# A change to a kernel

A Trainium2 kernel in raw Bass. Each change is traced through the code before it is run; then its result is given, and at the end why.

## The inputs

From the reference program:

~~~python
D_MODEL = 1024
BATCH = 1
SEQ = 512
DEPTH = 2
BLOCK_Q = 128
EPS = 1e-6
NEG_INF = -1e30
ROPE_THETA = 10000.0
MLA_HEADS = 8
MLA_Q_RANK = 256
MLA_KV_RANK = 128
MLA_NOPE = 64
MLA_ROPE = 32
MLA_QK = MLA_NOPE + MLA_ROPE
MLA_V = 64
SB_HEADS = 8
SB_DIM = 64
SB_WIDTH = SB_HEADS * SB_DIM
FOX_HEADS = 16
FOX_DIM = 64
FOX_WIDTH = FOX_HEADS * FOX_DIM
D_FF = ((8 * D_MODEL // 3 + 255) // 256) * 256
EVEN_IN = MLA_Q_RANK + MLA_KV_RANK + MLA_ROPE + 3 * SB_WIDTH
EVEN_OUT = MLA_HEADS * MLA_V + SB_WIDTH
ODD_IN = 3 * FOX_WIDTH + FOX_HEADS
ODD_OUT = FOX_WIDTH
DEPTH_2 = 1
N_MEM = 256
MLSTM_HEADS = 4
MLSTM_HEAD_DIM = D_MODEL // MLSTM_HEADS
MLSTM_DIM = MLSTM_HEADS * MLSTM_HEAD_DIM
MLSTM_CHUNK = 128
CONV_WIDTH = 4
SGU_GROUPS = 8
SGU_GROUP_DIM = D_MODEL // SGU_GROUPS
SGU_DIM = SGU_GROUPS * SGU_GROUP_DIM
SGU_CHUNK = 128
N_BRANCH = 2
IN_WIDTHS = (2 * MLSTM_DIM, MLSTM_DIM, MLSTM_DIM, MLSTM_HEADS, MLSTM_HEADS, SGU_DIM, SGU_DIM, N_BRANCH * D_MODEL)
def setup_inputs(seed=0):
    out = dict(first_inputs(seed))
    for name, value in second_inputs(seed + 1).items():
        if name != "x":
            out[name + "_2"] = value
    return out
def setup_inputs(seed=0):
    import zlib
    import numpy as np
    out = dict(_drawn_inputs(seed))
    spreads = {}
    factors = {'l0_mla_q_a_norm': 3.482,
     'l0_mla_q_norm': 2.677,
     'l0_mla_k_norm': 2.927,
     'norm_mix_g_2': 4.083,
     'b_gate_2': 8.0,
     'conv_b_2': 35.214,
     'mh_norm_g_2': 8.0,
     'sgu_norm_g_2': 5.923,
     'b_s_2': 5.2,
     'norm_x_g_2': 8.0,
     'norm_mem_g_2': 8.0,
     'norm_moe_g_2': 3.078,
     'b_rg_2': 29.988,
     'b_re_2': 19.912,
     'norm_f_g_2': 7.947}
    for name, (base, spread) in spreads.items():
        noise = np.random.default_rng([zlib.crc32(name.encode()), seed]).standard_normal(out[name].shape)
        drawn = base * np.exp(spread * noise) if base else spread * noise
        out[name] = __import__('jax').numpy.asarray(drawn.astype(out[name].dtype))
    for name, factor in factors.items():
        out[name] = (out[name] * factor).astype(out[name].dtype)
    return out
~~~

## The kernel

This version passes the check below. Parts that the changes do not touch are left out, as marked.

~~~python
from contextlib import ExitStack
import numpy as np
import concourse.bass as bass
from concourse import mybir
F32 = mybir.dt.float32
I32 = mybir.dt.int32
F32R = mybir.dt.float32r
U32 = mybir.dt.uint32
ALU = mybir.AluOpType
ACT = mybir.ActivationFunctionType
AX = mybir.AxisListType.X
P = 128
S = 512
NT = S // P
D = 1024
KD = D // P
# ... lines 17 to 20 left out
SLOT = 4096
NS = 3
PIECE = 2048
# ... lines 24 to 28 left out
QK = NOPE + RO
MH = 8
# ... lines 31 to 41 left out
G8 = 8
NE = 32
# ... lines 44 to 50 stand in the diff
        self.h, self.l, self.high_f = high, low, high.bitcast(F32)
    def __getitem__(self, at):
        return Pair(self.h[at], self.l[at])
class Chain:
    def __init__(self, eng, sem):
        self.eng, self.sem, self.n = eng, sem, 0
    def mark(self, ins):
        self.n += 1
        ins.then_inc(self.sem, 1)
# ... lines 60 to 68 left out
def kernel_body(nc, I, out):
# ... lines 70 to 72 left out
    def sb(name, shape, dt=F32):
        return ctx.enter_context(nc.sbuf_tensor(name, shape, dt))
    def sem(name):
        return ctx.enter_context(nc.semaphore(name))
    with ctx:
        def sb_twice(name, shape):
            plain = sb(name, shape)
            at = nc.sbuf_base - 4 * int(np.prod(shape[1:]))
            return plain, nc.alloc_sbuf_tensor_at(name + "_parts", shape, F32R, offset=at)
        ident = sb("ident", [P, P])
# ... lines 83 to 85 left out
        rank1 = sb("rank1", [P, P])
# ... lines 87 to 90 left out
        eidx = sb("eidx", [P, NE])
# ... lines 92 to 114 left out
        actT, actR = sb_twice("actT", [P, KD, S])
# ... lines 116 to 120 left out
        def area(base, off, *shape, dt=F32):
            n = int(np.prod(shape))
            assert base + off + n <= free, (off, n, free - base)
            at = (base + off, n, dt == F32R)
            if at not in placed:
                placed[at] = nc.alloc_sbuf_tensor_at(f"area{len(placed)}", [P, n], dt, offset=arena + 4 * (base + off))
            v = placed[at][:, :]
            if len(shape) == 2:
                v = v.rearrange("p (a b) -> p a b", b=shape[1])
            if len(shape) == 3:
                v = v.rearrange("p (a b c) -> p a b c", b=shape[1], c=shape[2])
            return v
# ... lines 133 to 139 left out
        def moe(off, *shape):
            return area(NS * SLOT + NMB * 2 * MP, off, *shape)
        ps = ctx.enter_context(nc.psum_tensor("ps", [P, NBANK, BANK], F32))
# ... lines 143 to 169 left out
        s_pt, s_pe = sem("s_pt"), sem("s_pe")
# ... lines 171 to 179 stand in the diff
        q_ms, q_mr, q_dg, q_mt, q_mh = (sem(n) for n in ("q_ms", "q_mr", "q_dg", "q_mt", "q_mh"))
        l_ws, l_me = sem("l_ws"), sem("l_me")
        b_sc, b_t1, b_sp, b_m1, b_w, b_m2 = (sem(n) for n in ("b_sc", "b_t1", "b_sp", "b_m1", "b_w", "b_m2"))
# ... lines 183 to 196 stand in the diff
            counts[s.name] = b + n
# ... lines 198 to 206 left out
        class Weights:
            def __init__(self, loads, kt, n, runs, last=True):
# ... lines 209 to 217 left out
                for i, (k0, k1) in enumerate(self.cuts):
                    b = len(pieces) % 2
                    used = (mm, self.m0 + runs) if last and i == len(self.cuts) - 1 else (pu, use(pu, 1) + 1)
# ... lines 221 to 223 left out
            def product(self, pe, operands, dst, free, need=None, mid=None):
                for i, (k0, k1) in enumerate(self.cuts):
                    pe.wait_ge(w_lo, self.at + i + 1)
# ... lines 227 to 244 left out
        def high(eng, p):
# ... lines 246 to 251 left out
            else:
                eng.activation(w.h, raw, ACT.Copy).then_inc(w_hi, 1)
        def low(dve, p):
            raw, _, w, _ = pieces[p]
            dve.wait_ge(w_hi, p + 1)
            dve.tensor_tensor(w.l, raw, w.high_f, ALU.subtract).then_inc(w_lo, 1)
# ... lines 258 to 288 left out
        class Groups:
# ... lines 290 to 302 left out
            def wait_free(self, eng, g):
                if self.held[g]:
                    other, at = self.held[g]
                    if other.freed[at][0]:
                        eng.wait_ge(*other.freed[at])
# ... lines 308 to 313 left out
        class Norm:
# ... lines 315 to 322 left out
            def chunk_act(self, act, k):
# ... lines 324 to 327 left out
                act.activation(low_x.h[:, k, :], xT[:, k, :], ACT.Copy, scale=self.g(k)).then_inc(n_hi, 1)
# ... lines 329 to 368 left out
        def norm_stage(src, dst, gain, tiles, buf, early=None):
# ... lines 370 to 474 left out
        def take_act(act, src, dst, scale=1.0):
# ... lines 476 to 478 left out
        def plain_stage(jobs, gr, norm, norm_job, norm_g, split, meet=True):
            order = [job for job, _, _, _ in jobs]
# ... lines 481 to 518 left out
        def out_stage(src, wts, gain, row=True, before=None, ready=None):
# ... lines 520 to 526 left out
            first = jobs[0].w.at
# ... lines 528 to 578 left out
        def product_stage(oT, need, first, wts, gain, row=True):
# ... lines 580 to 608 left out
        def ffn(norm, before, wg, wu, wd, gain, row=True):
# ... lines 610 to 618 left out
            for c0, c1 in runs:
# ... lines 620 to 628 left out
                for h in range(2):
                    for a, b in ((k0, mid), (mid, k1)):
                        jobs.append((Cols(gr, g, gu[:, a - k0:, :], S,
                                          [(kpc(wd[a * P:b * P, h * 512:h * 512 + 512]), 0)], kt=b - a,
                                          more=b < k1, past=a > k0), "down" if b == k1 else "more", (h, a)))
# ... lines 634 to 720 left out
        class Attention:
# ... lines 722 to 833 left out
            def dve(self, dve, ch, v):
                units, mlstm, length = self.units, self.mlstm, self.length
                last = 4 <= v < units + 4 and len(self.vb) > 1
# ... lines 837 to 1059 left out
        def angles_dve(dve, ch):
# ... lines 1061 to 1065 left out
            magic = 1.5 * 2.0 ** 23
# ... lines 1067 to 1106 left out
        if on(1):
# ... lines 1108 to 1182 left out
            def l0_act(act, ch):
# ... lines 1184 to 1225 left out
                for n in range(2 * NT):
# ... lines 1227 to 1230 left out
                    dst = head_sq[:, n % 2, 0:MH * QK] if n < NT else (
# ... lines 1232 to 1383 left out
            Pb2, PT2, T1 = work(3072, 4, 512), work(5120, 2, 512), work(6144, 4, 512)
# ... lines 1385 to 1420 left out
            def sb_copy(act, u):
                if 0 <= u < U0:
# ... lines 1423 to 1426 left out
                    act.activation(PT2[:, u % 2, 0:L], ps[:, 5, 0:L], ACT.Copy).then_inc(b_pe, 1)
# ... lines 1428 to 1435 left out
            def sb_less(dve, ch, u, scanned):
                if 0 <= u < U0:
                    p = Pb2[:, u % 4, 0:causal(u)]
                    ch.wait(scanned)
                    dve.tensor_tensor(p, sb_bank(u), p, ALU.subtract).then_inc(b_w, 1)
# ... lines 1441 to 1512 left out
        nothing = maskz[:, 0:256].rearrange("p (o c) -> p o c", o=1).to_broadcast([P, 4, 256])
# ... lines 1514 to 1520 stand in the diff
            FW = 65
            PAIR = 4 * NT * FW
            fox_qk = work(A0, KD * PAIR).rearrange("p (a w b t c) -> p a w b t c", a=KD, w=2, b=2, t=NT)
# ... lines 1524 to 1560 left out
            def fp_act(act, ch):
                n = 0
                fsp.start(act)
                for job, R, j in qk_jobs:
# ... lines 1565 to 1567 left out
                    for t in range(NT):
# ... lines 1569 to 1572 left out
                        act.activation(head_rows(R, t, j), job.src(t).rearrange("p (a b c) -> p a b c", b=2, c=64),
                                       ACT.Copy, scale=rx[:, t:t + 1]).then_inc(ea, 1)
# ... lines 1575 to 1636 left out
            def fp_po(po, ch):
# ... lines 1638 to 1640 left out
                for which, R in enumerate((FQr, FKr)):
# ... lines 1642 to 1644 left out
                    po.tensor_tensor(s_, s_, nhalf[:, :].to_broadcast([P, nn]), ALU.pow).then_inc(rsd, 1)
# ... lines 1646 to 1658 left out
            first, to = [], 2 * PIECE * (1 - len(pieces) % 2)
# ... lines 1660 to 1667 left out
        if on(5):
# ... lines 1669 to 1887 left out
            def mg_act(act, ch):
# ... lines 1889 to 1892 left out
                for j, (job, (_, kind, half, _)) in enumerate(zip(gj, spec)):
# ... lines 1894 to 1916 left out
                    for t in range(NT):
# ... lines 1918 to 1926 left out
                        else:
# ... lines 1928 to 1930 left out
                            act.activation(b, job.src(t), kind, scale=rx[:, t:t + 1]).then_inc(mida, 1)
# ... lines 1932 to 1938 left out
            def mg_dve(dve, ch):
# ... lines 1940 to 1944 left out
                def finish(n, j, t):
                    kind, half, bcol = spec[j][1:]
# ... lines 1947 to 2009 left out
            def mg_po(po, ch):
                po.wait_ge(q_rd, 1)
                ch(po.tensor_scalar(st[:, 0:16], st[:, 0:16], 1.0 / DH, EPS, ALU.mult, ALU.add))
                po.tensor_tensor(st[:, 0:16], st[:, 0:16], nhalf[:, :].to_broadcast([P, 16]), ALU.pow).then_inc(q_rt, 1)
# ... lines 2014 to 2017 left out
                po.tensor_tensor(ss[:, 0:4], ss[:, 0:4], nhalf[:, :].to_broadcast([P, 4]), ALU.pow).then_inc(q_vr, 1)
# ... lines 2019 to 2023 left out
                po.tensor_tensor(ss[:, 4:6], ss[:, 4:6], nhalf[:, :].to_broadcast([P, 2]), ALU.pow).then_inc(q_mr, 1)
# ... lines 2025 to 2028 left out
        if on(6):
# ... lines 2030 to 2058 left out
            first, to = [], 2 * PIECE * (1 - len(pieces) % 2)
# ... lines 2060 to 2066 left out
        if on(7):
            NR, NPB = 5, 4
            PB = NR * SLOT
# ... lines 2070 to 2092 stand in the diff
            ROW = early_work(1808, NT, NE)
            T32 = early_work(1936, 2 * NT, NE)
            LT = early_work(2192, S)
# ... lines 2096 to 2098 left out
            extra = early_work(2752, NE)
            before_e = early_work(2784, NE)
            shift = early_work(2816, NE)
            row0 = early_work(2848, NE)
# ... lines 2103 to 2110 stand in the diff
            gt = Groups(8, "X")
            for g in range(8):
                gt.freed[g] = norm.freed if g == 1 else (None, 0)
            m_lt, m_lg, m_as, m_rk, m_e1, m_e2 = (sem(n) for n in ("m_lt", "m_lg", "m_as", "m_rk", "m_e1", "m_e2"))
            m_xt, m_id, m_is, m_fin, m_sel = (sem(n) for n in ("m_xt", "m_id", "m_is", "m_fin", "m_sel"))
# ... lines 2116 to 2121 stand in the diff
            def first_of(dve, ch, oh, vals, m, n, tmpv):
                ch(dve.tensor_reduce(m, vals, AX, ALU.max))
                ch(dve.tensor_tensor(oh, vals, b3(m, n), ALU.is_equal))
                ch(dve.tensor_tensor(oh, oh, desc[:, NE - n:NE].rearrange("p (o c) -> p o c", o=1
                                                                          ).to_broadcast([P, NT, n]), ALU.mult))
                ch(dve.tensor_reduce(tmpv, oh, AX, ALU.max))
# ... lines 2128 to 2152 stand in the diff
                        to = ps[:, 2 + 2 * (t % 3) + c, j * P:j * P + P]
                        pe.matmul(to, low_x.h[:, 4 * c + j, t * P:t * P + P], identR[:, :], start=True, stop=False)
                        m = pe.matmul(to, low_x.l[:, 4 * c + j, t * P:t * P + P], identR[:, :], start=False, stop=True)
                m.then_inc(m_xt, 1)
            def router_pe(pe):
# ... lines 2158 to 2179 left out
                wide = P + NE
                pe.matmul(ps[:, 0, 0:wide], tri[:, :], flat, start=True, stop=False)
                for d in range(1, NT + 1):
                    m = pe.matmul(ps[:, 0, NE * d:wide], ones[:, :], flat[:, 0:wide - NE * d], start=False, stop=(d == NT))
# ... lines 2184 to 2190 stand in the diff
                                      start=(t == 0), stop=(t == NT - 1))
                    m.then_inc(m_fr, 1)
                turn_rows(pe, 0)
            def first_rows_act(act):
                for c in range(2):
                    act.wait_ge(m_fr, c + 1)
                    act.activation(XR[0][:, c * 512:c * 512 + 512], ps[:, 2 + c, :], ACT.Copy).then_inc(m_fe, 1)
            def router_act(act, ch):
                act.activation(identR[:, :], ident[:, :], ACT.Copy).then_inc(m_id, 1)
# ... lines 2200 to 2212 left out
                act.activation(s1[:, 5, :], s1[:, 5, :], ACT.Exp).then_inc(m_e2, 1)
            def router_dve(dve, ch):
                norm.sums_dve(dve, gt, 1)
# ... lines 2216 to 2222 stand in the diff
                    ch.mark(dve.scalar_tensor_tensor(out=LG[:, t, :],
# ... lines 2224 to 2229 left out
                T1 = T32[:, 0:NT, :]
# ... lines 2231 to 2242 left out
                dve.tensor_tensor(As[:, 0:NT, :], A2[:, 0:NT, :], A2[:, NT:2 * NT, :], ALU.add).then_inc(m_as, 1)
                dve.tensor_tensor(s1[:, 5, :], m2, m1, ALU.subtract).then_inc(m_e1, 1)
# ... lines 2245 to 2265 stand in the diff
                for k in range(2):
# ... lines 2267 to 2275 left out
                ch(dve.tensor_tensor(s1[:, 6, :], s1[:, 6, :], s1[:, 7, :], ALU.mult))
                ch(dve.reciprocal(gate[:, 0, :], s1[:, 6, :]))
# ... lines 2278 to 2284 stand in the diff
                                     ALU.is_lt))
                ch(dve.tensor_reduce(val[0:1, 1:1 + NOVER], h1, AX, ALU.add))
                ch(dve.tensor_scalar(val[0:1, 1:1 + NOVER], val[0:1, 1:1 + NOVER], NE - 1.0, None, ALU.min))
                dve.tensor_copy(ft[0:1, :], val[0:1, :]).then_inc(m_done, 1)
            def ex_po(po, ch):
# ... lines 2290 to 2293 left out
                po.wait_ge(zeroed, 16 * len(blocks_to_zero))
                for k in range(2):
                    for t in range(NT):
                        po.indirect_dma_start(
                            out=xs, out_offset=bass.IndirectOffsetOnAxis(ap=rowu[:, k * NT + t:k * NT + t + 1], axis=0),
                            in_=xn[:, t, :], in_offset=None).then_inc(m_sc, 16)
# ... lines 2300 to 2306 stand in the diff
                    act.wait_ge(x_use, p - NPB + 1)
                act.activation(w.h, raw, ACT.Copy).then_inc(x_hi, 1)
            def split_low(dve, p):
# ... lines 2310 to 2408 stand in the diff
                    for q in range(NOVER):
                        nest.enter_context(eng.If(n_over > q))
# ... lines 2411 to 2534 stand in the diff
            fsq = area(0, 8 * D, D)
            y = area(0, 9 * D, NT, D)
# ... lines 2537 to 2556 left out
            def fin_dve(dve, ch):
# ... lines 2558 to 2561 left out
                for t in range(NT):
                    for k in range(2):
# ... lines 2564 to 2566 left out
                        if k == 0:
                            dve.wait_ge(tr, trf + t + 1)
                            rows = ps[:, 2 * t:2 * t + 2, :]
                        else:
                            rows = y[:, t, :].rearrange("p (b c) -> p b c", b=2)
# ... lines 2572 to 2598 left out
        def run(eng, which, chain):
            ch = Chain(eng, chain)
            met = 0
            for n, st_ in enumerate(stages):
                if which == 3:
                    for at, dst, src, s in late:
                        if at == n:
                            eng.dma_start(dst, src).then_inc(s, 16)
# ... lines 2607 to 2625 left out
        def _(sp):
            def small_rows():
                for dst, src in crows[NROW:]:
                    sp.dma_start(dst, src).then_inc(c_row, 16)
# ... lines 2630 to 2632 left out
            for c, (loads, kt, n, _) in enumerate(chunks):
                if c >= NS:
                    sp.wait_ge(w_lo, chunks[c - NS][3])
                v = ring[c % NS][:, :kt * n].rearrange("p (k c) -> p k c", c=n)
                for src, c0 in loads:
                    with nc.allow_non_contiguous_dma(reason="narrow weights: gates and router"):
                        sp.dma_start(v[:, :, c0:c0 + src.shape[2]], src).then_inc(w_full[c % NS], 16)
# ... lines 2640 to 2645 left out
                if FIRST_ZERO <= c < FIRST_ZERO + len(blocks_to_zero):
                    if c == FIRST_ZERO:
                        sp.wait_ge(c_id, 1)
# ... lines 2649 to 2652 left out
            if on(7):
                def load(i, e):
# ... lines 2655 to 2666 stand in the diff
                sp.wait_ge(m_done, 1)
                sp.wait_ge(m_gt, 2)
# ... lines 2669 to 2687 stand in the diff
                for t in range(NT):
                    sp.wait_ge(xsd, last_x[1] + t + 1)
                    sp.dma_start(out[0, t * P:(t + 1) * P, :], y[:, t, :]).then_inc(out_s, 16)
            sp.wait_ge(out_s, 16 * NT)
# ... lines 2692 to 2715 left out
~~~

## The check

Each version is built for the chip and then run in the instruction-level simulator with its race detector on. The run must end, and the outputs must be finite and agree with the reference within bounds. A version can fail by a data race, a semaphore race, a deadlock, NaN or inf, wrong values, a read of memory that it has not written, or a refusal by the build. The simulator fills memory that was never written with NaN and refuses most reads of bytes that still belong to an earlier tile.

## Change 1, to the kernel above

~~~diff
--- before.py
+++ after.py
@@ -44,7 +44,9 @@
 NGR = 4
 EPG = NE // NGR
 EF = 512
-NOVER = 7
+BL = 64
+NOVER = 15
+NROWS = 3072
 START, END = 1, 7
 class Pair:
     def __init__(self, high, low):
@@ -171,9 +173,9 @@
         s_o, s_on = sem("s_o"), sem("s_on")
         s_nm, s_oh, s_ol = sem("s_nm"), sem("s_oh"), sem("s_ol")
         s_pr, s_pre = sem("s_pr"), sem("s_pre")
-        s_t1, s_sp, s_m1, s_w, s_m2 = sem("s_t1"), sem("s_sp"), sem("s_m1"), sem("s_w"), sem("s_m2")
+        s_t1 = sem("s_t1")
         out_s = sem("out_s")
-        f_ab, f_ln, f_sum, f_cum, f_ct = (sem(n) for n in ("f_ab", "f_ln", "f_sum", "f_cum", "f_ct"))
+        f_ab, f_ln, f_sum, f_cum = (sem(n) for n in ("f_ab", "f_ln", "f_sum", "f_cum"))
         i_in, i_ct = sem("i_in"), sem("i_ct")
         q_hs, q_rd, q_rt, q_hn = (sem(n) for n in ("q_hs", "q_rd", "q_rt", "q_hn"))
         q_vs, q_vr, q_vn, q_wt, q_wm, q_mix = (sem(n) for n in ("q_vs", "q_vr", "q_vn", "q_wt", "q_wm", "q_mix"))
@@ -183,14 +185,14 @@
         b_ex, b_pt, b_pe, b_o, b_on = (sem(n) for n in ("b_ex", "b_pt", "b_pe", "b_o", "b_on"))
         h_hi, h_rk, h_sq, h_rd, h_sum, h_inv = (sem(n) for n in ("h_hi", "h_rk", "h_sq", "h_rd", "h_sum", "h_inv"))
         m_gxh, m_gxl, m_gt = sem("m_gxh"), sem("m_gxl"), sem("m_gt")
-        m_si, m_hb, m_tr, m_hh, m_hl = sem("m_si"), sem("m_hb"), sem("m_tr"), sem("m_hh"), sem("m_hl")
+        m_si, m_hb, m_tr, m_hh = sem("m_si"), sem("m_hb"), sem("m_tr"), sem("m_hh")
         m_o, m_st = sem("m_o"), sem("m_st")
         x_hi, x_lo, x_use = sem("x_hi"), sem("x_lo"), sem("x_use")
         g_in = [sem(f"g_in{j}") for j in range(8)]
         g_use = sem("g_use")
         if on(7):
-            obuf = nc.dram_tensor("expert_rows", [(NE + NOVER) * P, D], F32, kind="Internal").ap()
-            xs = nc.dram_tensor("expert_inputs", [(NE + NOVER) * P, D], F32, kind="Internal").ap()
+            obuf = nc.dram_tensor("expert_rows", [NROWS, D], F32, kind="Internal").ap()
+            xs = nc.dram_tensor("expert_inputs", [NROWS, D], F32, kind="Internal").ap()
         counts = {}
         def use(s, n):
             b = counts.get(s.name, 0)
@@ -1514,7 +1516,7 @@
         FIRST_ZERO = 10
         blocks_to_zero = []
         if on(7):
-            blocks_to_zero = [(xs, n) for n in range(NE + NOVER)] + [(obuf, n) for n in range(NE, NE + NOVER)]
+            blocks_to_zero = [(xs, n) for n in range(NROWS // P)] + [(obuf, n) for n in range(NE * BL // P, NROWS // P)]
         if on(2):
             norm, split = ffn(norm, split, I["l0_w_gate"], I["l0_w_up"], I["l0_w_down"], G_A1, False)
         if on(3):
@@ -2070,23 +2072,23 @@
             EX = PB + NPB * 2 * PIECE
             def moe(off, *shape):
                 return area(EX, off, *shape)
-            def moe_parts(high, low, *shape):
-                return Pair(*(area(EX, off, *shape, dt=F32R) for off in (high, low)))
             def early_work(off, *shape):
                 return area(3 * SLOT, off, *shape)
             raws = ring + [area(0, i * SLOT, SLOT) for i in range(NS, NR)]
             XR = [moe(0, D), moe(D, D)]
             HS = moe(2048, 512)
             HB = moe(2560, 512)
-            HT = moe_parts(3072, 3584, 4, P)
+            HT = moe(3072, 4, P)
+            US = moe(3584, 512)
             OB = moe(4096, D)
-            s1 = early_work(3712, 16, NT)
+            s1 = early_work(3920, 16, NT)
             gate = rinv[:, :].rearrange("p (k t) -> p k t", k=2)
             identR = area(PB + 2 * 2 * PIECE, 0, P, dt=F32R)
             gfin = moe(0, D)
-            x_halves = actR[:, :, :].rearrange("p (b a) s -> p b (a s)", b=4)
-            XT = [Pair(*(x_halves[:, 2 * b + i, :].rearrange("p (k s) -> p k s", s=P) for i in range(2)))
-                  for b in range(2)]
+            def pair_of_blocks(v, i):
+                return v[:, 4 * i:4 * i + 4, :].rearrange("p a s -> p (a s)").rearrange(
+                    "p (b k c) -> p b k c", b=2, k=KD)
+            XT = [pair_of_blocks(actR, i) for i in range(2)]
             LG = early_work(1024, NT, NGR + NE)
             A2 = early_work(1168, 2 * NT, NE)
             As = early_work(1424, NT + 1, NE)
@@ -2103,8 +2105,9 @@
             val = early_work(2880, 16)
             hits = early_work(2912, NOVER, NE)
             xn = area(4 * SLOT, 0, NT, D)
-            chosen = early_work(3136, NT, P)
-            first_rank = early_work(3648, NT)
+            chosen = early_work(3392, NT, P)
+            chosen_by_block = early_work(3392, 2 * NT, BL)
+            first_rank = early_work(3904, NT, 2)
             rowu = sb("rowu", [P, 2 * NT], U32)
             rw = Weights([(kpc(I["w_rg_2"][0]), 0), (kpc(I["w_re_2"][0]), NGR)], KD, P, 1)
             split.w.append(rw)
@@ -2116,6 +2119,7 @@
             m_fr, m_fe = sem("m_fr"), sem("m_fe")
             m_xn, m_row, m_done, m_sc = sem("m_xn"), sem("m_row"), sem("m_done"), sem("m_sc")
             m_xr = [sem("m_xr0"), sem("m_xr1")]
+            m_gl, m_gs, m_ul, m_us, m_dn, m_hz = (sem(n) for n in ("m_gl", "m_gs", "m_ul", "m_us", "m_dn", "m_hz"))
             w_raw = w_moe + [sem(f"w_raw{i}") for i in range(NS, NR)]
             def b3(v, n):
                 return v.rearrange("p (a o) -> p a o", o=1).to_broadcast([P, v.shape[1], n])
@@ -2128,25 +2132,23 @@
                 ch(dve.tensor_tensor(oh, oh, b3(tmpv, n), ALU.is_equal))
             order = [(0, 0), (0, 1)]
             for n in range(NE):
-                order += ([(0, 2), (1, 0), (1, 1)] if n == 0 else
-                          [(n + 1, 0), (n, 2), (n + 1, 1)] if n + 1 < NE else [(n, 2)])
+                order += [(n + 1, 0), (n + 1, 1), (n, 2)] if n + 1 < NE else [(n, 2)]
             for n in range(NE, NE + NOVER):
                 order += [(n, j) for j in range(3)]
             place_of = {m: i for i, m in enumerate(order)}
-            def pieces_of(n, j):
-                i = place_of[n, j]
-                return 2 * i, 2 * i + 1
-            def used(n, j):
-                return pieces_of(n, j)[1] + 1
+            def piece(n, j, half):
+                return 4 * n + 2 * j + half
+            def rows_of(n):
+                return n // 2 if n < NE else NE // 2 + n - NE
+            def side_of(n):
+                return n % 2 if n < NE else 0
             def raw_matrix(i):
                 return raws[i % NR].rearrange("p (k c) -> p k c", c=(EF, EF, D)[order[i][1]])
             def split_of(p):
-                w = raw_matrix(p // 2)
-                kt = w.shape[1] // 2
+                w = raw_matrix(place_of[p // 4, p % 4 // 2])
                 at = 2 * PIECE * (p % NPB)
                 h = p % 2
-                return w[:, kt * h:kt * h + kt, :], Pair(*(area(PB, at + o, kt, w.shape[2], dt=F32R)
-                                                           for o in (0, PIECE)))
+                return w[:, 4 * h:4 * h + 4, :], Pair(*(area(PB, at + o, 4, EF, dt=F32R) for o in (0, PIECE)))
             def rows_pe(pe, t):
                 for c in range(2):
                     for j in range(4):
@@ -2184,7 +2186,7 @@
                 m.then_inc(m_rk, 1)
             def first_rows_pe(pe):
                 pe.wait_ge(m_xn, NT)
-                pe.wait_ge(m_sel, NT)
+                pe.wait_ge(m_sel, 1)
                 for c in range(2):
                     for t in range(NT):
                         m = pe.matmul(ps[:, 2 + c, :], chosen[:, t, :], xn[:, t, c * 512:c * 512 + 512],
@@ -2216,7 +2218,7 @@
                 dve.wait_ge(mm, rw.m0 + 1)
                 dve.tensor_copy(LT[0:NGR + NE, :], ps[0:NGR + NE, 0, :]).then_inc(m_lt, 1)
                 ch.mark(dve.memset(As[:, NT, :], 0.0))
-                ch.mark(dve.tensor_scalar(row0, eidx[:, :], float(P), -1.0, ALU.mult, ALU.add))
+                ch.mark(dve.tensor_scalar(row0, eidx[:, :], float(BL), -1.0, ALU.mult, ALU.add))
                 dve.wait_ge(m_lg, 1)
                 norm.wait_col(dve)
                 for t in range(NT):
@@ -2245,21 +2247,25 @@
                 split_low(dve, 0)
                 dve.wait_ge(m_rk, 1)
                 RK = ps[:, 0, 0:P].rearrange("p (t e) -> p t e", t=NT)
-                ch(dve.tensor_tensor(first_rank, RK[:, :, 0], As[:, 0:NT, 0], ALU.mult))
-                for t in range(NT):
-                    dve.tensor_scalar(chosen[:, t, :], rank1[:, :], first_rank[:, t:t + 1], None,
-                                      ALU.is_equal).then_inc(m_sel, 1)
+                ch(dve.tensor_tensor(first_rank, RK[:, :, 0:2], As[:, 0:NT, 0:2], ALU.mult))
+                wide = [P, 2 * NT, BL]
+                dve.tensor_tensor(chosen_by_block,
+                                  rank1[:, 0:BL].rearrange("p (o s) -> p o s", o=1).to_broadcast(wide),
+                                  first_rank.rearrange("p t b -> p (t b)").rearrange("p (a o) -> p a o", o=1
+                                                                                    ).to_broadcast(wide),
+                                  ALU.is_equal).then_inc(m_sel, 1)
                 cnt = ps[:, 0, P:P + NE]
-                ch(dve.tensor_scalar(extra, cnt, P + 0.5, None, ALU.is_gt))
-                ch(dve.scalar_tensor_tensor(out=extra, in0=cnt, scalar=2 * P + 0.5, in1=extra, op0=ALU.is_gt, op1=ALU.add))
-                ch(dve.scalar_tensor_tensor(out=extra, in0=cnt, scalar=3 * P + 0.5, in1=extra, op0=ALU.is_gt, op1=ALU.add))
+                magic = 1.5 * 2.0 ** 23
+                ch(dve.tensor_scalar(extra, cnt, 1.0 / BL, -1.0 / BL - 0.5 + 0.5 / BL, ALU.mult, ALU.add))
+                ch(dve.tensor_scalar(extra, extra, magic, magic, ALU.add, ALU.max))
+                ch(dve.tensor_scalar(extra, extra, magic, None, ALU.subtract))
                 ch(dve.tensor_tensor_scan(before_e, ones[:, 0:NE], extra, 0.0, ALU.mult, ALU.add))
                 ch.mark(dve.tensor_tensor(ROW, RK, row0.rearrange("p (o e) -> p o e", o=1).to_broadcast([P, NT, NE]),
                                           ALU.add))
                 ch(dve.tensor_tensor(shift, before_e, extra, ALU.subtract))
                 ch(dve.tensor_tensor(shift, shift, eidx[:, :], ALU.subtract))
-                ch(dve.tensor_scalar(shift, shift, float(P), float((NE - 1) * P), ALU.mult, ALU.add))
-                ch(dve.scalar_tensor_tensor(out=T1, in0=RK, scalar=P + 0.5,
+                ch(dve.tensor_scalar(shift, shift, float(BL), float((NE - 1) * BL), ALU.mult, ALU.add))
+                ch(dve.scalar_tensor_tensor(out=T1, in0=RK, scalar=BL + 0.5,
                                             in1=shift.rearrange("p (o e) -> p o e", o=1).to_broadcast([P, NT, NE]),
                                             op0=ALU.is_gt, op1=ALU.mult))
                 ch(dve.tensor_tensor(ROW, ROW, T1, ALU.add))
@@ -2278,7 +2284,6 @@
                 ch.mark(dve.tensor_tensor(gate[:, 1, :], gate[:, 0, :], s1[:, 5, :], ALU.mult))
                 h1 = hits[0:1, :, :]
                 wide = [1, NOVER, NE]
-                ch.mark(dve.memset(val[:, 8:16], 0.0))
                 ch.mark(dve.tensor_copy(val[:, 0:1], before_e[:, NE - 1:NE]))
                 ch(dve.tensor_tensor(h1, before_e[0:1, :].rearrange("p (o c) -> p o c", o=1).to_broadcast(wide),
                                      rank1[0:1, 0:NOVER].rearrange("p (q o) -> p q o", o=1).to_broadcast(wide),
@@ -2300,7 +2305,7 @@
                     po.memset(em[:, k:k + 1], 0.0).then_inc(m_is, 1)
             def split_high(act, p):
                 raw, w = split_of(p)
-                i = p // 2
+                i = place_of[p // 4, p % 4 // 2]
                 if p % 2 == 0:
                     act.wait_ge(w_raw[i % NR], 16 * (i // NR + 1))
                 if p >= NPB:
@@ -2310,99 +2315,104 @@
                 raw, w = split_of(p)
                 dve.wait_ge(x_hi, p + 1)
                 dve.tensor_tensor(w.l, raw, w.high_f, ALU.subtract).then_inc(x_lo, 1)
-            def turn_rows(pe, n):
-                if n:
-                    pe.wait_ge(m_xr[n % 2], 16 * (n // 2 + n % 2))
+            def turn_rows(pe, m):
+                if m:
+                    pe.wait_ge(m_xr[m % 2], 16 * (m // 2 + m % 2))
                 else:
                     pe.wait_ge(m_fe, 2)
                 for half in range(2):
-                    if n:
-                        pe.wait_ge(m_gxl, 2 * (n - 1) + half + 1)
+                    if m:
+                        pe.wait_ge(m_gxl, 2 * (m - 1) + half + 1)
                     for j in range(4):
-                        m = pe.transpose(ps[:, 2 + half, j * P:j * P + P],
-                                         XR[n % 2].rearrange("p (s k) -> p k s", k=KD)[:, 4 * half + j, :], ident[:, :])
-                    m.then_inc(m_gt, 1)
-            def cols_high(act, n):
+                        t = pe.transpose(ps[:, 2 + half, j * P:j * P + P],
+                                         XR[m % 2].rearrange("p (s k) -> p k s", k=KD)[:, 4 * half + j, :], ident[:, :])
+                    t.then_inc(m_gt, 1)
+            def turned_rows(half, sides):
+                return ps[:, 2 + half, :].rearrange("p (k b s) -> p b k s", k=4, b=2)[:, 0:sides]
+            def cols_high(act, m, sides=2):
                 for half in range(2):
-                    act.wait_ge(m_gt, 2 * n + half + 1)
-                    act.activation(XT[n % 2].h[:, 4 * half:4 * half + 4, :],
-                                   ps[:, 2 + half, :].rearrange("p (k s) -> p k s", k=4), ACT.Copy).then_inc(m_gxh, 1)
-            def cols_low(dve, n):
+                    act.wait_ge(m_gt, 2 * m + half + 1)
+                    act.activation(XT[m % 2][:, 0:sides, 4 * half:4 * half + 4, 0:BL], turned_rows(half, sides),
+                                   ACT.Copy).then_inc(m_gxh, 1)
+            def cols_low(dve, m, sides=2):
                 for half in range(2):
-                    dve.wait_ge(m_gxh, 2 * n + half + 1)
-                    d = XT[n % 2][:, 4 * half:4 * half + 4, :]
-                    dve.tensor_tensor(d.l, ps[:, 2 + half, :].rearrange("p (k s) -> p k s", k=4), d.high_f,
-                                      ALU.subtract).then_inc(m_gxl, 1)
-            def three(pe, dst, a, b, first, last):
-                pe.matmul(dst, a.h, b.h, start=first, stop=False)
-                pe.matmul(dst, a.l, b.h, start=False, stop=False)
-                return pe.matmul(dst, a.h, b.l, start=False, stop=last)
+                    dve.wait_ge(m_gxh, 2 * m + half + 1)
+                    k = slice(4 * half, 4 * half + 4)
+                    dve.tensor_tensor(XT[m % 2][:, 0:sides, k, BL:P], turned_rows(half, sides),
+                                      XT[m % 2][:, 0:sides, k, 0:BL].bitcast(F32), ALU.subtract).then_inc(m_gxl, 1)
             def up(pe, n, j, half):
-                p = pieces_of(n, j)[half]
-                if half == 0:
-                    if j == 0:
-                        pe.wait_ge(m_gxl, 2 * n + (2 if n else 1))
-                        if n:
-                            pe.wait_ge(m_si, n)
-                    elif n:
-                        pe.wait_ge(m_hb, n)
-                if n == 0 and j == 0 and half:
-                    pe.wait_ge(m_gxl, 2)
+                if half == 0 and n:
+                    pe.wait_ge(*((m_gs, n) if j == 0 else (m_us, n)))
+                if j == 0:
+                    pe.wait_ge(m_gxl, 2 * rows_of(n) + half + 1)
+                p = piece(n, j, half)
                 pe.wait_ge(x_lo, p + 1)
-                w = split_of(p)[1]
+                x, w = XT[rows_of(n) % 2], split_of(p)[1]
                 for k in range(4):
-                    m = three(pe, ps[:, 4 + j, :], XT[n % 2][:, 4 * half + k, :], w[:, k, :],
-                              half == 0 and k == 0, half == 1 and k == 3)
+                    pe.matmul(ps[:, 4 + j, :], x[:, side_of(n), 4 * half + k, :], w.h[:, k, :],
+                              start=(half == 0 and k == 0), stop=False)
+                    m = pe.matmul(ps[:, 4 + j, :], x[:, side_of(n), 4 * half + k, :], w.l[:, k, :],
+                                  start=False, stop=(half == 1 and k == 3))
                 m.then_inc(x_use, 1)
+            def gate_low(act, n):
+                act.wait_ge(x_use, piece(n, 0, 1) + 1)
+                if n:
+                    act.wait_ge(m_hb, n)
+                act.activation(HS[0:BL, :], ps[BL:P, 4, :], ACT.Copy).then_inc(m_gl, 1)
+            def gate_sum(dve, n):
+                dve.wait_ge(m_gl, n + 1)
+                dve.tensor_tensor(HS[0:BL, :], ps[0:BL, 4, :], HS[0:BL, :], ALU.add).then_inc(m_gs, 1)
+            def silu(act, n):
+                act.wait_ge(m_gs, n + 1)
+                act.activation(HS[0:BL, :], HS[0:BL, :], ACT.Silu).then_inc(m_si, 1)
+            def up_low(act, n):
+                act.wait_ge(x_use, piece(n, 1, 1) + 1)
+                if n:
+                    act.wait_ge(m_hb, n)
+                act.activation(US[0:BL, :], ps[BL:P, 5, :], ACT.Copy).then_inc(m_ul, 1)
+            def gated(dve, n):
+                dve.wait_ge(m_ul, n + 1)
+                dve.tensor_tensor(US[0:BL, :], ps[0:BL, 5, :], US[0:BL, :], ALU.add).then_inc(m_us, 1)
+                dve.wait_ge(m_us, n + 1)
+                dve.wait_ge(m_si, n + 1)
+                if n:
+                    dve.wait_ge(m_tr, n)
+                dve.tensor_tensor(HB[0:BL, :], HS[0:BL, :], US[0:BL, :], ALU.mult).then_inc(m_hb, 1)
             def turn(pe, n):
                 pe.wait_ge(m_hb, n + 1)
                 if n:
-                    pe.wait_ge(m_hl, n)
+                    pe.wait_ge(m_hh, n)
+                else:
+                    pe.wait_ge(m_hz, 1)
                 for j in range(4):
                     m = pe.transpose(ps[:, 1, j * P:j * P + P], HB.rearrange("p (s k) -> p k s", k=4)[:, j, :],
                                      ident[:, :])
                 m.then_inc(m_tr, 1)
-            def down(pe, n, half):
-                p = pieces_of(n, 2)[half]
-                if half == 0:
-                    pe.wait_ge(m_hl, n + 1)
-                    if n:
-                        pe.wait_ge(m_o, 2 * n)
-                pe.wait_ge(x_lo, p + 1)
-                w = split_of(p)[1]
-                for k in range(2):
-                    for c in range(2):
-                        m = three(pe, ps[:, 6 + c, :], HT[:, 2 * half + k, :], w[:, k, c * 512:c * 512 + 512],
-                                  half == 0 and k == 0, half == 1 and k == 1)
-                m.then_inc(x_use, 1)
-            def silu(act, n):
-                act.wait_ge(x_use, used(n, 0))
-                if n:
-                    act.wait_ge(m_hb, n)
-                act.activation(HS, ps[:, 4, :], ACT.Silu).then_inc(m_si, 1)
-            def gated(dve, n):
-                dve.wait_ge(x_use, used(n, 1))
-                dve.wait_ge(m_si, n + 1)
-                if n:
-                    dve.wait_ge(m_tr, n)
-                dve.tensor_tensor(HB, HS, ps[:, 5, :], ALU.mult).then_inc(m_hb, 1)
-            def turned_high(act, n):
+            def turned_copy(act, n):
                 act.wait_ge(m_tr, n + 1)
                 if n:
-                    act.wait_ge(x_use, used(n - 1, 2))
-                act.activation(HT.h, ps[:, 1, :].rearrange("p (k s) -> p k s", k=4), ACT.Copy).then_inc(m_hh, 1)
-            def turned_low(dve, n):
-                dve.wait_ge(m_hh, n + 1)
-                dve.tensor_tensor(HT.l, ps[:, 1, :].rearrange("p (k s) -> p k s", k=4), HT.high_f,
-                                  ALU.subtract).then_inc(m_hl, 1)
+                    act.wait_ge(m_dn, n)
+                act.activation(HT, ps[:, 1, :].rearrange("p (k s) -> p k s", k=4), ACT.Copy).then_inc(m_hh, 1)
+            def down(pe, n):
+                pe.wait_ge(m_hh, n + 1)
+                if n:
+                    pe.wait_ge(m_o, 2 * n)
+                i = place_of[n, 2]
+                pe.wait_ge(w_raw[i % NR], 16 * (i // NR + 1))
+                w = raw_matrix(i)
+                for k in range(4):
+                    for c in range(2):
+                        m = pe.matmul(ps[:, 6 + c, :], HT[:, k, :], w[:, k, c * 512:c * 512 + 512],
+                                      start=(k == 0), stop=(k == 3))
+                m.then_inc(m_dn, 1)
             def store(act, n):
-                act.wait_ge(x_use, used(n, 2))
+                act.wait_ge(m_dn, n + 1)
                 if n:
                     act.wait_ge(m_st, n * 16)
                 for h in range(2):
-                    act.activation(OB[:, h * 512:h * 512 + 512], ps[:, 6 + h, :], ACT.Copy).then_inc(m_o, 1)
+                    act.activation(OB[0:BL, h * 512:h * 512 + 512], ps[0:BL, 6 + h, :], ACT.Copy).then_inc(m_o, 1)
                 act.wait_ge(m_o, n * 2 + 2)
-                act.dma_start(obuf[n * P:n * P + P, :], OB).then_inc(m_st, 16)
+                act.dma_start(obuf[n * BL:n * BL + BL, :], OB[0:BL, :]).then_inc(m_st, 16)
             def over(eng, body):
                 n_over = eng.value_load(ft[0:1, 0:1], min_val=0, max_val=NOVER)
                 with ExitStack() as nest:
@@ -2411,124 +2421,131 @@
                         body(q, NE + q)
             def expert_of(eng, q):
                 return eng.value_load(ft[0:1, 1 + q:2 + q], min_val=0, max_val=NE - 1)
-            main = 2 * 3 * NE
+            main = 4 * NE
             def ex_pe(pe, ch):
                 router_pe(pe)
                 first_rows_pe(pe)
                 for j in range(2):
                     for half in range(2):
                         up(pe, 0, j, half)
-                turn(pe, 0)
-                down(pe, 0, 0)
-                turn_rows(pe, 1)
-                down(pe, 0, 1)
                 for half in range(2):
                     up(pe, 1, 0, half)
-                turn_rows(pe, 2)
+                turn(pe, 0)
                 for half in range(2):
                     up(pe, 1, 1, half)
+                down(pe, 0)
+                turn_rows(pe, 1)
                 for n in range(1, NE):
                     if n + 1 < NE:
-                        up(pe, n + 1, 0, 0)
+                        for half in range(2):
+                            up(pe, n + 1, 0, half)
                     turn(pe, n)
                     if n + 1 < NE:
-                        up(pe, n + 1, 0, 1)
-                    down(pe, n, 0)
-                    if n + 2 < NE:
-                        turn_rows(pe, n + 2)
-                    down(pe, n, 1)
+                        up(pe, n + 1, 1, 0)
+                    down(pe, n)
+                    if n % 2 == 0 and n + 2 < NE:
+                        turn_rows(pe, n // 2 + 1)
                     if n + 1 < NE:
-                        for half in range(2):
-                            up(pe, n + 1, 1, half)
+                        up(pe, n + 1, 1, 1)
                 pe.wait_ge(m_done, 1)
                 def body(q, n):
-                    turn_rows(pe, n)
+                    turn_rows(pe, rows_of(n))
                     for j in range(2):
                         for half in range(2):
                             up(pe, n, j, half)
                     turn(pe, n)
-                    for half in range(2):
-                        down(pe, n, half)
+                    down(pe, n)
                 over(pe, body)
             def ex_act(act, ch):
                 router_act(act, ch)
                 first_rows_act(act)
                 cols_high(act, 0)
+                gate_low(act, 0)
                 split_high(act, 4)
                 silu(act, 0)
                 split_high(act, 5)
+                up_low(act, 0)
                 split_high(act, 6)
-                turned_high(act, 0)
                 split_high(act, 7)
+                split_high(act, 8)
+                gate_low(act, 1)
+                turned_copy(act, 0)
+                split_high(act, 9)
+                silu(act, 1)
+                split_high(act, 10)
+                store(act, 0)
                 cols_high(act, 1)
-                split_high(act, 8)
-                split_high(act, 9)
-                cols_high(act, 2)
-                split_high(act, 10)
                 for n in range(1, NE):
-                    p = 6 * n + 5
-                    store(act, n - 1)
-                    silu(act, n)
-                    for q in range(p, p + 6):
+                    p = 4 * n + 7
+                    more = n + 1 < NE
+                    up_low(act, n)
+                    for q in range(p, p + 2):
                         if q < main:
                             split_high(act, q)
-                        if q == p + 2:
-                            turned_high(act, n)
-                        if q == p + 4 and n + 2 < NE:
-                            cols_high(act, n + 2)
-                store(act, NE - 1)
+                    if more:
+                        gate_low(act, n + 1)
+                    turned_copy(act, n)
+                    if p + 2 < main:
+                        split_high(act, p + 2)
+                    if more:
+                        silu(act, n + 1)
+                    if p + 3 < main:
+                        split_high(act, p + 3)
+                    store(act, n)
+                    if n % 2 == 0 and n + 2 < NE:
+                        cols_high(act, n // 2 + 1)
                 act.wait_ge(m_st, 16 * NE)
                 act.wait_ge(m_done, 1)
                 def body(q, n):
-                    cols_high(act, n)
-                    p = pieces_of(n, 0)[0]
+                    cols_high(act, rows_of(n), 1)
                     for i in range(4):
-                        split_high(act, p + i)
+                        split_high(act, 4 * n + i)
+                    gate_low(act, n)
                     silu(act, n)
-                    for i in range(4, 6):
-                        split_high(act, p + i)
-                    turned_high(act, n)
+                    up_low(act, n)
+                    turned_copy(act, n)
                     store(act, n)
                     act.wait_ge(m_st, 16 * (n + 1))
                 over(act, body)
                 act.activation(mx[:, 0:1], mx[:, 0:1], ACT.Copy).then_inc(m_fin, 1)
             def ex_dve(dve, ch):
                 router_dve(dve, ch)
+                dve.memset(HB[BL:P, :], 0.0).then_inc(m_hz, 1)
                 cols_low(dve, 0)
                 dve.wait_ge(m_is, 1)
                 split_low(dve, 2)
                 split_low(dve, 3)
                 dve.wait_ge(m_is, 2)
+                gate_sum(dve, 0)
                 split_low(dve, 4)
                 gated(dve, 0)
-                turned_low(dve, 0)
-                split_low(dve, 5)
-                split_low(dve, 6)
-                split_low(dve, 7)
+                for p in range(5, 9):
+                    split_low(dve, p)
+                gate_sum(dve, 1)
+                split_low(dve, 9)
+                split_low(dve, 10)
                 cols_low(dve, 1)
-                split_low(dve, 8)
-                split_low(dve, 9)
-                cols_low(dve, 2)
-                split_low(dve, 10)
                 for n in range(1, NE):
-                    p = 6 * n + 5
-                    for q in range(p, p + 6):
+                    p = 4 * n + 7
+                    gated(dve, n)
+                    for q in range(p, p + 2):
                         if q < main:
                             split_low(dve, q)
-                        if q == p:
-                            gated(dve, n)
-                        if q == p + 1:
-                            turned_low(dve, n)
-                        if q == p + 4 and n + 2 < NE:
-                            cols_low(dve, n + 2)
+                    if n + 1 < NE:
+                        gate_sum(dve, n + 1)
+                    if p + 2 < main:
+                        split_low(dve, p + 2)
+                    if n % 2 == 0 and n + 2 < NE:
+                        cols_low(dve, n // 2 + 1)
+                    if p + 3 < main:
+                        split_low(dve, p + 3)
                 dve.wait_ge(m_done, 1)
                 def body(q, n):
-                    cols_low(dve, n)
-                    p = pieces_of(n, 0)[0]
-                    for i in range(6):
-                        split_low(dve, p + i)
+                    cols_low(dve, rows_of(n), 1)
+                    for i in range(4):
+                        split_low(dve, 4 * n + i)
+                    gate_sum(dve, n)
                     gated(dve, n)
-                    turned_low(dve, n)
                 over(dve, body)
             stage(ex_pe, ex_act, ex_dve, ex_po, False)
             gbuf = area(0, 0, 8, D)
@@ -2655,12 +2672,13 @@
                     j = order[i][1]
                     src = I[("w1_2", "w3_2", "w2_2")[j]][0, bass.ds(e, 1)].rearrange("o (p k) c -> p (o k) c", p=P)
                     if i >= NR:
-                        sp.wait_ge(x_lo, 2 * (i - NR) + 2)
+                        n, kind = order[i - NR]
+                        sp.wait_ge(*((m_dn, n + 1) if kind == 2 else (x_lo, piece(n, kind, 1) + 1)))
                     sp.dma_start(raw_matrix(i), src).then_inc(w_raw[i % NR], 16)
-                def load_rows(n):
-                    if n >= 2:
-                        sp.wait_ge(m_gt, 2 * (n - 1))
-                    sp.dma_start(XR[n % 2], xs[n * P:n * P + P, :]).then_inc(m_xr[n % 2], 16)
+                def load_rows(m, first_row, rows):
+                    if m >= 2:
+                        sp.wait_ge(m_gt, 2 * (m - 1))
+                    sp.dma_start(XR[m % 2][0:rows, :], xs[first_row:first_row + rows, :]).then_inc(m_xr[m % 2], 16)
                 sp.wait_ge(w_lo, chunks[-1][3])
                 for i in range(NS):
                     load(i, order[i][0])
@@ -2669,19 +2687,20 @@
                 load(3, order[3][0])
                 load(5, order[5][0])
                 sp.wait_ge(m_sc, 16 * 2 * NT)
-                load_rows(1)
+                load_rows(1, P, P)
                 load(4, order[4][0])
-                load_rows(2)
                 for i in range(6, 3 * NE):
-                    if (i - NR) % 3 == 0 and (i - NR) // 3 + 2 < NE:
-                        load_rows((i - NR) // 3 + 2)
-                    load(i, order[i][0])
+                    n, kind = order[i]
+                    m = n // 2 + 1
+                    if kind == 0 and n % 2 == 0 and m < NE // 2:
+                        load_rows(m, m * P, P)
+                    load(i, n)
                 sp.wait_ge(m_done, 1)
                 n_over = sp.value_load(ft[0:1, 0:1], min_val=0, max_val=NOVER)
                 with ExitStack() as nest:
                     for q in range(NOVER):
                         nest.enter_context(sp.If(n_over > q))
-                        load_rows(NE + q)
+                        load_rows(NE // 2 + q, (NE + q) * BL, BL)
                         e = expert_of(sp, q)
                         for j in range(3):
                             load(3 * (NE + q) + j, e)
~~~

### Trace

**Step 1. The hunks, in order.**
- Constants: `BL = 64`, `NOVER = 15`, `NROWS = 3072`.
- Semaphores: `s_sp, s_m1, s_w, s_m2, f_ct, m_hl` go; `m_gl, m_gs, m_ul, m_us, m_dn, m_hz` come. Six for six.
- `obuf`, `xs`: `NROWS` rows each; `blocks_to_zero` is resized.
- Tiles: `HT` plain F32, new `US`, `OB` kept, `s1` at 3920, `XT` laid as [block, k, 64 high | 64 low] over `actR`.
- `chosen`, `chosen_by_block` at 3392; `first_rank` at 3904, NT by 2.
- `order` is permuted; `piece`, `rows_of`, `side_of` replace `pieces_of`, `used`.
- Router: `m_sel` counted once, overflow count by rounding, shift in units of 64.
- `turn_rows`, `cols_high`, `cols_low` work per pair m; `up` makes two products; `gate_low`, `gate_sum`, `up_low`, `turned_copy` and a whole `down` are new or changed. Banks 1 to 7.
- `ex_pe`, `ex_act`, `ex_dve` are re-ordered.
- SP: `load` waits on `m_dn` or `x_lo`; `load_rows(m, first_row, rows)`; the explicit `load_rows(2)` goes.

**Step 2. Space and row counts.** `hits` is 2912 + 15*32 = 3392, `chosen` ends at 3904, `first_rank` at 3912, and `s1` at 3920 + 64 = 3984, below SLOT 4096. `val` needs 1 + 15 = 16 columns and has 16. `HT` is 3072..3584, `US` 3584..4096. Rows needed are (32 + 15)*64 = 3008, within 3072. With 512 tokens and two choices, 1024/64 = 16 full blocks allow at most 15 extras. These counts agree.

**Step 3. Does the packed product give the right number?** `XT` has 2*8*128 = 2048 columns from `v[:, 4*i:4*i+4, :]`. Stationary columns 0..63 hold high parts and 64..127 low, so bank 4 + j has high products on partitions 0..63 and low products above. Both `w.h` and `w.l` are multiplied, and `gate_sum` adds the halves: (h+l)(wh+wl). Each group starts at `half == 0 and k == 0` and ends at half 1, k 3. The arithmetic stands.

**Step 4. Banks 4 and 5, `HS`, `US`, `HB`.** Could `up(n+1, 0)` overwrite bank 4 early? It waits for `m_gs` n+1, raised by `gate_sum(n)` after `m_gl`, so both readers are finished. Bank 5 is held by `m_us` in the same way. `gate_low` and `up_low` wait for `m_hb` n before rewriting `HS` and `US`; `gated` waits for `m_tr` n before `HB`. The upper half of `HB` comes from `memset(HB[BL:P, :])` with `m_hz`, which `turn(0)` awaits. All ordered.

**Step 5. Banks 1, 6, 7 and the raw ring.** `turn(n)` waits `m_hh` n; `turned_copy(n)` waits `m_dn` n before rewriting `HT`; `down(n)` waits `m_o` 2n. The down matrix is read unsplit from the ring, and its successor waits `(m_dn, n + 1)`. Both matmul operands there are F32. `x_use` is now raised only by `up`, in the order 0, 1, 2, ..., which matches `piece` 4n + 2j + half. Nothing is open here.

**Step 6. The order list by hand.** `order` starts [(0,0),(0,1)]; n = 0 adds (1,0),(1,1),(0,2); n = 1 adds (2,0),(2,1),(1,2); n = 2 adds (3,0),(3,1),(2,2); n = 3 adds (4,0),... So the indices are:
- 2 = (1,0), 3 = (1,1), 4 = (0,2)
- 5 = (2,0), 6 = (2,1), 7 = (1,2)
- 8 = (3,0), 11 = (4,0), 17 = (6,0), 23 = (8,0).

Matrix (n,0), n at least 1, sits at 3n - 1.

**Step 7. Which row pairs does SP load?** Outside the loop SP issues `load(3)`, `load(5)`, then `load_rows(1, P, P)`, then `load(4)`. The loop is `for i in range(6, 3 * NE)` with `m = n // 2 + 1` and `if kind == 0 and n % 2 == 0 and m < NE // 2`. The first kind 0 entry is i = 8, n = 3, odd. The next is i = 11, n = 4, giving m = 3. Then n = 6 gives m = 4, and n = 28 gives m = 15; n = 30 gives 16, excluded. The entry with n = 2, which would give m = 2, is i = 5, issued by hand before the loop with no row load beside it. The diff deletes `load_rows(2)`. Is m = 2 loaded anywhere? The printed SP sequence from `sp.wait_ge(m_done, 1)` to the loop is complete, with only `load_rows(1, P, P)`. Pair 2 has no load.

**Step 8. What waits for it?** In `ex_pe`, at n = 2, `n % 2 == 0 and n + 2 < NE` calls `turn_rows(pe, 2)`, whose first line is `pe.wait_ge(m_xr[m % 2], 16 * (m // 2 + m % 2))`: `m_xr[0]` at least 16. Pair 0 is no DMA; it goes through `first_rows_act` and `m_fe`. The first `m_xr[0]` increment is therefore `load_rows(4, ...)` at i = 17. That call begins `sp.wait_ge(m_gt, 2 * (m - 1))`, which is `m_gt` at least 6. Each `turn_rows` raises `m_gt` twice: pair 0 gives 2, pair 1 gives 4, and 6 needs pair 2.

**Step 9. Can anything break the cycle?** PE stands at `m_xr[0]` with `m_gt` at 4. SP's `load_rows(3)` needs 4 and goes to `XR[1]`, raising `m_xr[1]`, which does not help. SP then reaches the `m_gt` 6 wait at the latest, or halts sooner on `x_lo` or `m_dn` counts that need PE. ACT stops at `cols_high(act, 2)`, waiting for `m_gt` 5, and DVE at `cols_low(dve, 2)`, waiting for `m_gxh` 5. No engine can raise `m_xr[0]`. Data values and timing play no part.

**Step 10. Is PE able to reach that point?** `up(2,0)` has pieces 8, 9, split in both prologues; their matrix i = 5 waits only for `x_lo` 2. `down(0)` needs slot 4, loaded after `m_sc`. `turn_rows(1)` finds `m_xr[1]` at 16. `split_high(12)` waits `x_use` 9, met by `up(2,0,0)`. `load(9)` waits `m_dn` 1. `down(1)` reads i = 7, waiting `x_lo` 6. At n = 2, `up(3,0)`, `turn(2)`, `up(3,1,0)` and `down(2)` have their inputs: i = 10 waits `x_lo` 10. PE arrives.

**Step 11. Remaining places.** The overflow bodies use `rows_of(32) = 16`, side 0, and `m_xr[0]` 128; that count too presumes the missing load. `turned_rows` gives three free dimensions for ACT and DVE, which is legal. Whether a removed semaphore name is still used in unprinted lines cannot be told.

**Step 12. Weighing.** No earlier race, bad operand or unwritten read was found. The missing load of pair 2 stops the run on every schedule: PE waits for SP on `m_xr[0]`, SP waits for PE on `m_gt`. The forecast is a deadlock in the expert stage, at the third pair of blocks.

Verdict before the run: it deadlocks (chance of passing: 3 in 100).

### Result

The version deadlocked.

~~~text
DeadlockException: Deadlock detected!
simulate(): machine quiescent with 11 timeline(s) still parked — deadlock:
  Core 0: PE waits for SP, SP waits for PE.
  The program has branches, so an instruction said to be still to come may never run.
  Core 0: PE is stuck at I-10617 (EventSemaphore, just before kernel.py:2327): m_xr0 (Sem241) is 0 and must be >= 16. SP I-22841 (DMACopy, kernel.py:2681) would add 16, but SP is stuck at it; 13 more instructions would add to it.
  Core 0: SP is stuck at I-22841 (DMACopy, kernel.py:2681): m_gt (Sem201) is 4 and must be >= 6. PE I-10621 (Matmult, kernel.py:2327) would add 1, but comes 4 instructions after I-10617, where PE is stuck; 57 more instructions would add to it.
  Core 0: PL is stuck at I-22517 (RegisterMove, just before kernel.py:2566): m_fin (Sem233) is 0 and must be >= 1. ACT I-17741 (Activation, kernel.py:2510) would add 1, but comes 812 instructions after I-16376, where ACT is stuck.
  Core 0: ACT is stuck at I-16376 (Activation, kernel.py:2335): m_gt (Sem201) is 4 and must be >= 5.
~~~

## Trying a fix

Steps 7 to 9 found this: PE needs m_xr0 at 16 and has 0, while SP's next load into XR[0], pair 4, needs m_gt at 6 and sees 4. Deleting load_rows(2) set it off. A repair supplies pair 2 by hand, as its weight load 5 precedes the loop.

~~~diff
--- before.py
+++ after.py
@@ -2690,4 +2690,5 @@
                 load_rows(1, P, P)
                 load(4, order[4][0])
+                load_rows(2, 2 * P, P)
                 for i in range(6, 3 * NE):
                     n, kind = order[i]
~~~

Pair 2 waits only for m_gt at 2, raised by turn_rows(pe, 0), and follows the m_sc wait and load(4). The even pairs 2 to 14 then give m_xr[0] 112, so pair 16 finds its 128; the odd pairs already agree. The remaining risk is a race, a wrong value or a second deadlock in the later pairs, the overflow bodies or left-out lines, none of which the stopped run reached. Chance of passing: 80 in 100.

The patched version passed the check.

The run confirms the forecast of a pass in the simulator; the patched version was not run on a chip. The patch cures the fault and gives up nothing of the change: `load(6)` waits for `x_lo` 4, which already follows `m_gt` 2. The call could also stand before `load(4)`. In the forecast, "none of which the stopped run reached" is too wide: the left-out lines of earlier stages had run.

## Why change 1 failed

A counting wait is met only if enough increments can come without passing the waiter, so each pair that PE turns after pair 0, which comes through `m_fe` and no DMA, needs its own row load, issued before SP waits for that pair's transposes. The rule comes from the wait counts in `turn_rows` and `load_rows`. Before the change the explicit `load_rows(2)` supplied block 2, and the loop loaded from block 3 on.

A chip would hang too: the cycle lies in the program's semaphore waits and needs no simulator rule. That was not run.

The trace in hindsight. Steps 6 to 8 decided it and hold: the indices of `order`, the entry that falls before the loop, and the cycle that follows from the gap.

The message confirms step 9 for PE, SP and ACT, and prints no line for DVE. It settles the doubt in "or halts sooner": SP did reach the wait for 6. Step 10, that PE arrives, is confirmed too.

Step 11 rested on left-out lines for the removed semaphore names; the program was built and run, so no such use stopped it. Step 12 found no earlier fault, and the pass of the patched version shows none behind the deadlock either.

To carry over. When a prefetch loop is re-indexed and its prologue copies are edited, list every item that a consumer waits for and match each to one producer call, above all those whose trigger index falls before the loop's first trip.
